# A change to a kernel

A Trainium2 kernel in Tile. Each change is traced through the code before it is run; then its result is given, and at the end why.

## The inputs

From the reference program:

~~~python
D_MODEL = 1024
BATCH = 1
SEQ = 256
DEPTH = 2
N_META = 16
CHUNK = 128
D_MIX = D_MODEL
RET_HEADS = 4
RET_DK = 128
RET_DV = 128
RET_WIDTH = RET_HEADS * RET_DV
RET_THETA = 10000.0
DIFF_HEADS = 4
DIFF_D = 64
DIFF_DV = 2 * DIFF_D
DIFF_WIDTH = DIFF_HEADS * DIFF_DV
ROPE_THETA = 500000.0
ROPE_DIMS = DIFF_D // 4
D_FF = 2816
EPS = 1e-6
IN_SIZES = (
    RET_HEADS * RET_DK,
    RET_HEADS * RET_DK,
    RET_WIDTH,
    RET_WIDTH,
    DIFF_HEADS * 2 * DIFF_D,
    DIFF_HEADS * 2 * DIFF_D,
    DIFF_WIDTH,
)
D_IN = sum(IN_SIZES)
DEPTH_2 = 1
GRID_W = 64
CTX_LEN = 256
HEAD_DIM = 64
A_WIDTH = D_MODEL // 4
A_HEADS = A_WIDTH // HEAD_DIM
A_CHUNK = 128
B_WIDTH = D_MODEL // 2
B_HEADS = B_WIDTH // HEAD_DIM
B_KV_HEADS = 2
B_GROUP = B_HEADS // B_KV_HEADS
B_KV_WIDTH = B_KV_HEADS * HEAD_DIM
Q_BLOCK = 128
ROPE_AXIS_DIM = HEAD_DIM // 2
ROPE_BASE = 10000.0
C_WIDTH = D_MODEL // 4
C_HEADS = C_WIDTH // HEAD_DIM
C_CHUNK = 64
MIX_WIDTH = A_WIDTH + B_WIDTH + C_WIDTH
def setup_inputs(seed=0):
    out = dict(first_inputs(seed))
    for name, value in second_inputs(seed + 1).items():
        if name != "x":
            out[name + "_2"] = value
    return out
def setup_inputs(seed=0):
    import zlib
    import numpy as np
    out = dict(_drawn_inputs(seed))
    spreads = {}
    factors = {'ctx_2': 3.681,
     'norm1_w_2': 8.0,
     'b_s_2': 8.0,
     'q_norm_w_2': 8.0,
     'k_norm_w_2': 8.0,
     'hgrn_norm_w_2': 8.0,
     'norm2_w_2': 6.037,
     'b_grp_2': 7.973,
     'b_exp_2': 26.775}
    for name, (base, spread) in spreads.items():
        noise = np.random.default_rng([zlib.crc32(name.encode()), seed]).standard_normal(out[name].shape)
        drawn = base * np.exp(spread * noise) if base else spread * noise
        out[name] = __import__('jax').numpy.asarray(drawn.astype(out[name].dtype))
    for name, factor in factors.items():
        out[name] = (out[name] * factor).astype(out[name].dtype)
    return out
~~~

## The kernel

This version passes the check below. Parts that the changes do not touch are left out, as marked.

~~~python
import itertools
import math
from contextlib import ExitStack
import numpy as np
import concourse.bass as bass
import concourse.tile as tile
from concourse import mybir
F32 = mybir.dt.float32
F32R = mybir.dt.float32r
I32 = mybir.dt.int32
AF = mybir.ActivationFunctionType
ALU = mybir.AluOpType
AX = mybir.AxisListType
PSUM = bass.MemoryType.PSUM
P = 128
D = 1024
KC = D // P
SEQ = 256
# ... lines 19 to 33 left out
    cos_r = np.repeat(np.cos(fr), 2, axis=1).T
    sin_r = np.repeat(np.sin(fr), 2, axis=1).T.copy()
    sin_r[0::2] *= -1
    r = 16
    inv = f(500000.0) ** (-np.arange(0, r, 2, dtype=f) / f(r))
    fd = (pos[:, None] * inv[None, :]).astype(f)
    emb = np.concatenate([fd, fd], axis=1)
    cos_d = np.ones((64, T), f)
    sin_d = np.zeros((64, T), f)
    cos_d[:r] = np.cos(emb).T
    sin_d[:r] = np.sin(emb).T
    sin_d[:r // 2] *= -1
    cos_d = np.concatenate([cos_d, cos_d])
    sin_d = np.concatenate([sin_d, sin_d])
    return np.concatenate([cos_r, sin_r, cos_d, sin_d], axis=1).astype(f)
PARTNER = ([i ^ 1 for i in range(32)], [i ^ 8 if i < 16 else i for i in range(32)])
def _decay():
    f = np.float32
    lg = np.log(f(1.0) - f(2.0) ** (f(-5.0) - np.arange(HEADS, dtype=f))).astype(f)
    rel = np.arange(T, dtype=f)[None, :] - np.arange(P, dtype=f)[:, None]
    out = np.zeros((P, HEADS, T), f)
    scale = f(P ** -0.5)
    for h in range(HEADS):
        out[:, h] = np.where(rel >= 0, np.exp(lg[h] * np.maximum(rel, 0)), 0).astype(f) * scale
    return out.reshape(P, HEADS * T)
def _tri():
    i = np.arange(P)
    return np.where(i[None, :] <= i[:, None], 0.0, -1e30).astype(np.float32)
def _sum_matrices():
    u = np.arange(P)[:, None]
    t = np.arange(P)[None, :]
    fs, bs_ = [], []
    for lv in range(LEVELS):
        bs = 2 << lv
        mid = (t // bs) * bs + bs // 2
        right = t >= mid
        f = np.where(right, (u >= mid) & (u <= t), (u > t) & (u < mid))
        b = np.where(right, (u >= mid) & (u < t), (u >= t) & (u < mid))
        r = right[0]
        fs.append(np.concatenate([f[:, ~r], f[:, r]], axis=1))
        bs_.append(np.concatenate([b[:, r], b[:, ~r]], axis=1))
    fs.append(u <= t)
    bs_.append(u >= t)
    out = []
    for i in range(0, LEVELS + 1, 2):
        out += fs[i:i + 2] + bs_[i:i + 2]
    out += [u > t, u < t]
    return np.concatenate(out, axis=1).astype(np.float32)
def _level_masks():
    s_ = np.arange(P)[:, None]
    t = np.arange(P)[None, :]
    out = []
    for lv in range(LEVELS):
        bs = 2 << lv
        out.append((s_ // bs == t // bs) & (s_ // (bs // 2) != t // (bs // 2)))
    return np.concatenate(out, axis=1).astype(np.int32)
def _axial_tables():
    f = np.float32
    row = np.repeat(np.arange(4), 64).astype(f)
    col = np.tile(np.arange(64), 4).astype(f)
    inv = (f(1.0) / (f(10000.0) ** (np.arange(0, 32, 2, dtype=f) / f(32)))).astype(f)
    ang = np.stack([row[:, None] * inv, col[:, None] * inv], axis=1)
    cos, sin = np.cos(ang), np.sin(ang)
    c = np.stack([cos, cos], axis=2).reshape(SEQ, 64)
    s_ = np.stack([-sin, sin], axis=2).reshape(SEQ, 64)
    both = np.stack([c, s_]).reshape(2, 2, P, 64).transpose(2, 0, 1, 3)
    return np.ascontiguousarray(both.reshape(P, 256)).astype(f)
def _router_constants():
    iota = np.broadcast_to(np.arange(64, dtype=np.float32), (P, 64))
    rev = np.broadcast_to(np.concatenate([np.arange(4, 0, -1), np.arange(32, 0, -1)]).astype(np.float32), (P, 36))
    before = (np.arange(P)[:, None] < np.arange(P)[None, :]).astype(np.float32)
    return np.concatenate([iota, rev, before], axis=1)
LEVELS = 7
NORM_K = 2
WARM = 24
LATE = 1
SETS = 1
T2 = 6
NPAIR = 16
CAP = 64
# ... lines 114 to 120 stand in the diff
    ("rcst", _router_constants),
    ("axial", _axial_tables),
    ("tab", _rotation_tables),
    ("decay", _decay),
    ("tri", _tri),
    ("ident", lambda: np.eye(P, dtype=np.float32)),
]
PF = {}
def _pf_layout():
    o = 0
    for name, n in (("f1n0", 8), ("f1n1", 8), ("mxn0", 8), ("mxn1", 8), ("f2n0", 8), ("f2n1", 8),
                    ("fin", 8), ("n1w", 8), ("gn0", 4), ("gn1", 4), ("sub0", 1), ("sub1", 1),
                    ("c", 8), ("cctx", 8), ("hgw", 1), ("n2w", 8)):
        PF[name] = (o, n)
        o += n
    return o
PF_N = _pf_layout()
class Kernel:
    def __init__(self, ctx, tc, A):
        self.ctx = ctx
        self.tc = tc
        self.nc = tc.nc
        self.A = A
    def pool(self, name, bufs=1, space=None, stack=None):
        kw = {"reuse_waits": "tile"} if space is None else {"space": space}
        if space is PSUM:
            kw["reuse_waits"] = "tile"
        return (stack or self.ctx).enter_context(self.tc.tile_pool(name=name, bufs=bufs, **kw))
    def setup(self):
        nc = self.nc
        cp = self.cp = self.pool("consts")
        self.pf = cp.tile([P, PF_N], F32, name="pf")
        self.ident = cp.tile([P, P], F32, name="ident")
        self.ones = cp.tile([P, P], F32, name="ones")
        nc.gpsimd.memset(self.ones, 1.0)
        self.ones_r = cp.tile([P, P], F32R, name="ones_r")
        nc.vector.tensor_copy(self.ones_r, self.ones)
        self.inv_d = cp.tile([P, 1], F32, name="inv_d")
        nc.gpsimd.memset(self.inv_d, 1.0 / D)
        self.mhalf = cp.tile([P, 32], F32, name="mhalf")
        nc.gpsimd.memset(self.mhalf, -0.5)
        self.eps_col = cp.tile([P, 1], F32, name="eps_col")
        nc.gpsimd.memset(self.eps_col, EPS)
        self.blk64 = cp.tile([P, P], F32, name="blk64")
        nc.gpsimd.memset(self.blk64, 0.0)
        for r in (slice(0, 64), slice(64, 128)):
            nc.gpsimd.memset(self.blk64[r, r], 1.0 / 64)
        self.ps = self.pool("ps", space=PSUM)
        self.dp = self.pool("dram", space=bass.MemoryType.DRAM)
        self.wp = self.pool("wp")
        pp = self.pool("pp")
        self.pp = pp
        self.hT = pp.tile([P, KC, T], F32, name="hT", tag="hT")
        self.g2row = pp.tile([P, D], F32, name="g2row")
        self.gp = self.pool("gp")
        xT = self.A["xT"].rearrange("(k p) t -> p k t", p=P)
        nc.sync.dma_start(self.pf, self.A["pf"])
        for k in range(0, KC, 2):
            eng = nc.sync if k % 4 else nc.scalar
            eng.dma_start(self.hT[:, k:k + 2], xT[:, k:k + 2])
        nc.scalar.dma_start(self.ident, self.A["ident"])
        nc.scalar.preload_act_table_set("silu_and_others") if SETS else None
        ps = self.aux("warm")
        for _ in range(WARM):
            nc.tensor.matmul(ps[:, :P], self.ones, self.ones, start=True, stop=True)
    def pfc(self, name, k=0):
        o, _ = PF[name]
        return self.pf[:, o + k:o + k + 1]
    def rsqrt(self, out, ms):
        n = ms.free_size() if hasattr(ms, "free_size") else int(np.prod(ms.shape[1:]))
        e = self.mhalf[:ms.shape[0], :n]
        self.nc.gpsimd.tensor_tensor(out, ms, e, op=ALU.pow)
    def load_w(self, src, n, cols=256):
        raw = self.wp.tile([P, n, cols], F32, name="raw", tag="raw", bufs=3)
        self.nc.sync.dma_start(raw, src)
        return raw
    def load_first(self, *srcs):
        raws = [self.wp.tile([P, KC, 256], F32, name="raw", tag="raw", bufs=3) for _ in srcs]
        for c in range(2):
            cs = slice(c * P, c * P + P)
# ... lines 201 to 241 left out
        ps = self.aux("nrm")
# ... lines 243 to 263 left out
        return self.ps.tile([P, 512], F32, name=name, tag="mm", bufs=3)
    def pbank(self, name, tag):
        return self.ps.tile([P, 512], F32, name=name, tag=tag, bufs=1)
    def aux(self, name):
        return self.pbank(name, "ot")
    def ffn(self, l, nm, T0):
        nc, N = self.nc, T - T0
        A = self.A
# ... lines 272 to 330 left out
    def mix(self, l, T0):
# ... lines 332 to 349 left out
        def start(work):
            if next(work, 0) is None:
                live.append(work)
        def step():
            now, live[:] = list(live), []
            live[:0] = [w for w in now if next(w, 0) is None]
# ... lines 356 to 359 left out
        def project(col0, n, use):
            for c2 in range(n // 2):
                raw = self.load_w(w_in[:, :, col0 + c2 * 256:col0 + c2 * 256 + 256], KC)
                for c in range(2):
# ... lines 364 to 372 left out
                    if work is not None:
# ... lines 374 to 599 left out
        sm = self.sm
# ... lines 601 to 700 left out
    def modulation(self):
# ... lines 702 to 760 left out
        self.iota, self.rev, self.before = cst[:, 0:64], cst[:, 64:100], cst[:, 100:100 + P]
# ... lines 762 to 767 left out
        ps = self.aux("cb")
# ... lines 769 to 791 left out
        ps = self.aux("cn")
# ... lines 793 to 810 left out
        ps = self.aux("rb")
# ... lines 812 to 823 left out
        nc, sm = self.nc, self.sm
# ... lines 825 to 838 left out
        ps = self.aux("fn")
# ... lines 840 to 858 left out
        ps = self.bank("tok", tag)
        pv = ps.rearrange("p (a b) -> p a b", a=2)
        for tt in range(2):
# ... lines 862 to 881 left out
        lf = self.sm.tile([P, 2, 256], F32, name="glf", tag="t2", bufs=T2)
        nc.vector.scalar_tensor_tensor(lf, z, 0.0, a, op0=ALU.min, op1=ALU.subtract)
        hi, lo = out
        nc.scalar.activation(hi, lf, AF.Copy)
        nc.vector.tensor_tensor(lo, lf, hi.bitcast(F32), op=ALU.subtract)
        k = self.xp.tile([P, 2, 256], F32, name="k" + name, tag="gk" + name[1])
        nc.vector.tensor_tensor(k, lf, z, op=ALU.subtract)
        nc.scalar.activation(k, k, AF.Exp)
        return hi, lo, k
    def head_rstd(self, src, n, bufs=2):
# ... lines 892 to 904 left out
        for tt in range(2):
# ... lines 906 to 913 left out
        for tt in range(2):
# ... lines 915 to 925 left out
        self.xq = self.pool("xq")
# ... lines 927 to 930 left out
    def mixer(self, stop):
        nc, A, xp, sm = self.nc, self.A, self.xp, self.sm
# ... lines 933 to 965 left out
        xh = self.xq.tile([P, KC, SEQ], F32R, name="xhi", tag="xhi")
# ... lines 967 to 1006 left out
        lf = self.xq.tile([P, 2, 2, 2, 256], F32R, name="lf", tag="lf")
# ... lines 1008 to 1020 left out
        rec = self.xq.tile([P, 4, 2, 256], F32, name="rec", tag="rec")
# ... lines 1022 to 1051 left out
        for q in range(4):
            xg = sm.tile([P, 2, SEQ], F32, name="xg", tag="t2", bufs=T2)
            for k in range(2):
                nc.gpsimd.tensor_scalar(xg[:, k], h(2 * q + k), self.pfc("fin", 2 * q + k), None, op0=ALU.mult)
            pt = self.bank("xtp", "tp")
            for tt in range(2):
                for k in range(2):
                    nc.tensor.transpose(pt[:, (2 * tt + k) * P:(2 * tt + k + 1) * P], xg[:, k, tt * P:(tt + 1) * P],
# ... lines 1060 to 1063 left out
        qs = self.xq.tile([P, 8, SEQ], F32, name="qs", tag="qs")
# ... lines 1065 to 1091 left out
        yh = self.gp.tile([P, KC, SEQ], F32R, name="yh", tag="ga")
        yl = self.gp.tile([P, KC, SEQ], F32R, name="yl", tag="gb")
# ... lines 1094 to 1108 left out
        nc.scalar.activation(yh[:, 0:2], pv, AF.Copy)
        nc.vector.tensor_tensor(yl[:, 0:2], pv, yh[:, 0:2].bitcast(F32), op=ALU.subtract)
# ... lines 1111 to 1121 left out
        ps = score_tile()
        for tt in range(2):
# ... lines 1124 to 1158 left out
        for tt, w2, m, kk in ((0, (fh, fl), m_sx, kfT[:, :, t0]), (1, (bh, bl), m_px, kbT[:, :, t1])):
# ... lines 1160 to 1182 left out
        for tt, stat, mov in ((0, wk[0], a1), (1, wk[1], a0)):
# ... lines 1184 to 1202 left out
        po = self.bank("oms", "po")
# ... lines 1204 to 1209 left out
        nc.scalar.activation(yh[:, 6:8], rr, AF.Copy)
        nc.vector.tensor_tensor(yl[:, 6:8], rr, yh[:, 6:8].bitcast(F32), op=ALU.subtract)
        pTs = self.xq.tile([P, 2, 4, SEQ], F32, name="pT", tag="xlo")
        for c in range(4):
            kv = c // 2
            for p in range(2):
                r = slice(64 * p, 64 * p + 64)
                pT = pTs[:, p]
                for tt in range(2):
# ... lines 1219 to 1232 left out
                    nc.scalar.activation(pT[:, :, tt * P:(tt + 1) * P], pt.rearrange("p (j i) -> p j i", j=4), AF.Copy)
# ... lines 1234 to 1238 left out
            nc.scalar.activation(yh[:, 2 + c], py[:, :SEQ], AF.Copy)
            nc.vector.tensor_tensor(yl[:, 2 + c], py[:, :SEQ], yh[:, 2 + c].bitcast(F32), op=ALU.subtract)
# ... lines 1241 to 1245 left out
        def out_part(tt, ws, ks):
            for k in ks:
                for b2 in range(2):
                    hi, lo = [w[:, k % 2] for w in ws[k // 2 % 2][b2]]
                    s, out = slice(tt * P, tt * P + P), pss[tt][b2]
                    nc.tensor.matmul(out, yh[:, k, s], hi, start=k == 0, stop=False)
                    nc.tensor.matmul(out, yl[:, k, s], hi, start=False, stop=False)
                    nc.tensor.matmul(out, yh[:, k, s], lo, start=False, stop=k == 5)
# ... lines 1254 to 1256 left out
                raw = self.wp.tile([P, 4, 512], F32, name="raw", tag="raw", bufs=3)
# ... lines 1258 to 1264 left out
        for tt in range(2):
# ... lines 1266 to 1271 left out
        if stop == "mixer":
            nc.sync.dma_start(A["d_x2"].rearrange("(a p) d -> p a d", p=P), self.xtok)
            for i, t in enumerate((yh, yl)):
                nc.gpsimd.dma_start(A["d_y%d" % i].rearrange("(k p) t -> p k t", p=P), t.bitcast(F32))
    def moe(self):
        nc, tc, A = self.nc, self.tc, self.A
        with ExitStack() as s:
            self.late = self.pool("late", stack=s)
            self.ep = ep = self.pool("ep", stack=s)
# ... lines 1281 to 1284 left out
            self.ring = (one(self.pp, "hT") + [raw] + one(self.xq, "sA", "sB", "lf", "xhi")
                         + one(self.xq, "rec", "qs", "xlo", "att") + [raw] * 2 + [whl] * 4 + one(self.gp, "gb")
                         + one(self.mw, *["e%d" % i for i in range(MW)]))
# ... lines 1288 to 1290 left out
    def loads(self, g):
        src = [tuple(self.A[n][0, 2 * g + j] for n in self.names) for j in range(2)]
        return list(self.weights(src, self.ring, g == NPAIR - 1))
    def pairs(self):
        end = NPAIR - 1
        ws = self.loads(0)
        cur = self.picked(0)
# ... lines 1298 to 1300 left out
        for g in range(NPAIR):
# ... lines 1302 to 1310 left out
            h = self.late.tile([P, 512], F32, name="h", tag="h", bufs=1)
            self.nc.scalar.activation(h, ph, AF.Silu)
            ph = self.mm("ph1")
            for kk in range(2):
                self.first(ph, cur, ws[2 + kk], kk)
            self.nc.vector.tensor_tensor(h, h, ph, op=ALU.mult)
            due = [slice(0, 512), slice(512, 1024)] if prev else []
            if g < end:
                nxt = self.picked(2 * (g + 1))
                self.tokens(nxt, range(KC))
            elif due:
                self.combine(prev, due.pop(0))
            pt = self.turned(h)
            if due:
                self.combine(prev, due.pop(0))
            hT = self.turned_out(pt)
            py = self.ps.tile([P, 2, 512], F32, name="py", tag="sc", bufs=1)
            if prev:
                cur["yh"], cur["yl"] = prev["yh"], prev["yl"]
            elif g:
                self.outputs(cur)
            if g < end:
                self.last(py, hT, ws[4], cur, 0, slice(0, 512))
                if due:
                    self.combine(prev, due.pop(0))
                flush = g + 1 == OVERFLOW
                if not flush:
                    self.slots(nxt, self.gate_te[:, :, 2 * g + 2:2 * g + 4])
                self.last(py, hT, ws[5], cur, 1, slice(0, 512))
                prev = cur
                if flush:
                    for n in range(2):
                        self.combine(prev, slice(512 * n, 512 * n + 512))
                    ws = self.loads(g + 1)
                    self.overflow()
                    prev = None
                cur = nxt
                continue
            due = []
            for n in range(2):
                for c in (slice(a, b) for a, b in zip(CUTS[True][n], CUTS[True][n][1:])):
                    self.last(py, hT, ws[4 + n], cur, n, c)
                    due.append(slice(512 * n + c.start, 512 * n + c.stop))
                    if len(due) > 1:
                        self.combine(cur, due.pop(0), True)
            self.combine(cur, due.pop(0), True)
    def overflow(self):
        nc, tc, A = self.nc, self.tc, self.A
        ring = [place for place in self.ring[:-12] if place[2] == 1]
        own = ring.pop(0)
        assert len(ring) > 1
        with tc.If(nc.values_load(self.most[0:1, 0:1], min_val=0, max_val=SEQ) > CAP,
                   preferred_fallthrough_block=False):
            with tc.For_i(0, NPAIR, 1) as iv:
                rg = self.sm.tile([P, 2, 2, 2], F32, name="rg", tag="rg", bufs=1)
                for q in range(2):
                    nc.gpsimd.dma_start(rg[:, q], self.rg_dram[q, :, :, bass.ds(iv * 2, 2)])
                for r in range(1, SEQ // CAP):
                    t = own[0].tile([P, 10, P], F32, name="own", tag=own[1], bufs=1)
                    cur = self.picked(None, r, rg[:, 0], t)
                    self.tokens(cur, range(KC))
                    self.slots(cur, rg[:, 1])
                    src = [tuple(A[n][0, bass.ds(iv * 2 + j, 1)].rearrange("e a b -> (e a) b") for n in self.names)
                           for j in range(2)]
                    w = self.weights(src, ring)
                    h = self.late.tile([P, 512], F32, name="h", tag="h", bufs=1)
                    for i in range(2):
                        ps = self.mm("ph%d" % i)
                        for kk in range(2):
                            self.first(ps, cur, next(w), kk)
                        if i:
                            nc.vector.tensor_tensor(h, h, ps, op=ALU.mult)
                        else:
                            nc.scalar.activation(h, ps, AF.Silu)
                    hT = self.turned_out(self.turned(h))
                    self.outputs(cur)
                    py = self.ps.tile([P, 2, 512], F32, name="py", tag="sc", bufs=1)
                    for n in range(2):
                        self.last(py, hT, next(w), cur, n, slice(0, 512))
                        self.combine(cur, slice(512 * n, 512 * n + 512))
    def outputs(self, cur):
        cur["yh"] = self.late.tile([P, D], F32R, name="yh", tag="yh", bufs=1)
        cur["yl"] = self.late.tile([P, D], F32R, name="yl", tag="yl", bufs=1)
    def route(self):
        nc, A, ep, sm = self.nc, self.A, self.ep, self.sm
        rev = self.rev
        before = ep.tile([P, P], F32R, name="before")
        nc.vector.tensor_copy(before, self.before)
        self.h2 = self.gp.tile([P, 2, D], F32, name="h2", tag="ga")
# ... lines 1400 to 1406 stand in the diff
                    kk = 4 * q + k
                    nc.tensor.transpose(pt[:, k * P:(k + 1) * P], self.xtok[:, tt, kk * P:(kk + 1) * P], self.ident)
                nc.scalar.activation(xT[:, 4 * q:4 * q + 4], pt.rearrange("p (k t) -> p k t", k=4), AF.Copy)
            for k in range(KC):
                nc.tensor.matmul(pl[:, tt, :36], xT[:, k], self.wr[:, k], start=k == 0, stop=k == KC - 1)
        ss = ep.tile([P, 2, 5], F32, name="ss2")
        for b2 in range(2):
            t = self.late.tile([P, 512], F32, name="xq", tag="h", bufs=1)
            nc.scalar.activation(t, self.xtok[:, 0, b2 * 512:b2 * 512 + 512], AF.Square, accum_out=ss[:, 0, b2:b2 + 1])
        nc.vector.tensor_tensor(ss[:, 0, 2:3], ss[:, 0, 0:1], ss[:, 0, 1:2], op=ALU.add)
        nc.vector.tensor_scalar(ss[:, 0, 3:4], ss[:, 0, 2:3], 1.0 / D, EPS, op0=ALU.mult, op1=ALU.add)
        self.rsqrt(ss[:, 0, 4:5], ss[:, 0, 3:4])
        bs = ep.tile([P, 2, 6], F32, name="bs2")
        for b2 in range(2):
            nc.vector.bn_stats(bs[:, b2], self.xtok[:, 1, b2 * 512:b2 * 512 + 512])
        nc.vector.bn_aggr(ss[:, 1, 0:2], bs)
        nc.vector.scalar_tensor_tensor(ss[:, 1, 2:3], ss[:, 1, 0:1], ss[:, 1, 0:1], ss[:, 1, 1:2], op0=ALU.mult,
                                       op1=ALU.add)
        nc.vector.tensor_scalar(ss[:, 1, 3:4], ss[:, 1, 2:3], EPS, None, op0=ALU.add)
        self.rsqrt(ss[:, 1, 4:5], ss[:, 1, 3:4])
        for tt in range(2):
            r = ss[:, tt, 4:5]
            nc.vector.scalar_tensor_tensor(L[:, tt], pl[:, tt, :36], r, self.cb, op0=ALU.mult, op1=ALU.add)
        for tt in range(2):
            r = ss[:, tt, 4:5]
            nc.scalar.activation(self.h2[:, tt], self.xtok[:, tt], AF.Copy, scale=r)
        cnt = [0]
        def t(*dims):
            cnt[0] += 1
            return sm.tile([P, 2] + list(dims), F32, name="r%d" % cnt[0], tag="r%d" % cnt[0], bufs=1)
        tt_, pool = nc.vector.tensor_tensor, nc.gpsimd.tensor_tensor
        per_group = lambda a: a[:, :, :, None].to_broadcast([P, 2, 4, 8])
        Lg, Le = L[:, :, 0:4], L[:, :, 4:36].rearrange("p a (g e) -> p a g e", g=4)
        rg, re = rev[:, None, 0:4].to_broadcast([P, 2, 4]), rev[:, 4:36].rearrange("p (g e) -> p g e", g=4)
        gmx, g2, sg = t(1), t(1), t(4)
        nc.vector.tensor_reduce(gmx[:, :, 0], Lg, axis=AX.X, op=ALU.max)
        tt_(sg, Lg, gmx.to_broadcast([P, 2, 4]), op=ALU.is_equal)
        tt_(sg, sg, rg, op=ALU.mult)
        nc.vector.tensor_reduce(g2[:, :, 0], sg, axis=AX.X, op=ALU.max)
        tt_(sg, sg, g2.to_broadcast([P, 2, 4]), op=ALU.is_equal)
        def first_max(x):
            mx, o, m2 = t(4), t(4, 8), t(4)
            nc.vector.tensor_reduce(mx, x, axis=AX.X, op=ALU.max)
            tt_(o, x, per_group(mx), op=ALU.is_equal)
            for a in range(2):
                tt_(o[:, a], o[:, a], re, op=ALU.mult)
            nc.vector.tensor_reduce(m2, o, axis=AX.X, op=ALU.max)
            tt_(o, o, per_group(m2), op=ALU.is_equal)
            return o, mx
        o1, m1 = first_max(Le)
        em = t(4, 8)
        nc.vector.scalar_tensor_tensor(em, o1, -1e38, Le, op0=ALU.mult, op1=ALU.add)
        o2, m2 = first_max(em)
        tt_(em, o1, o2, op=ALU.add)
        M = sm.tile([P, 2, 32], F32R, name="M", tag="M", bufs=1)
        tt_(M.rearrange("p a (g e) -> p a g e", g=4), em, per_group(sg), op=ALU.mult)
        pr = self.pbank("rk", "po").rearrange("p (a e) -> p a e", a=4)
        nc.tensor.matmul(pr[:, 0, :32], before, M[:, 0], start=True, stop=True)
        nc.tensor.matmul(pr[:, 1, :32], before, M[:, 1], start=True, stop=False)
        nc.tensor.matmul(pr[:, 1, :32], self.ones_r, M[:, 0], start=False, stop=True)
        nc.tensor.matmul(pr[:, 2, :32], self.ones_r, M[:, 0], start=True, stop=False)
        nc.tensor.matmul(pr[:, 2, :32], self.ones_r, M[:, 1], start=False, stop=True)
        self.place = ep.tile([P, 2, 32], F32, name="place")
        none = em.rearrange("p a g e -> p a (g e)")
        nc.vector.tensor_scalar(none, M.bitcast(F32), 1.0, -1e4, op0=ALU.subtract, op1=ALU.mult)
        tt_(self.place, pr[:, 0:2, :32], none, op=ALU.add)
        ge, gs, gm = t(4), t(1), t(4)
        pool(ge, Lg, gmx.to_broadcast([P, 2, 4]), op=ALU.subtract)
        nc.scalar.activation(ge, ge, AF.Exp)
        nc.vector.tensor_reduce(gs[:, :, 0], ge, axis=AX.X, op=ALU.add)
        tt_(m2, m2, m1, op=ALU.subtract)
        nc.scalar.activation(m2, m2, AF.Exp)
        nc.vector.scalar_tensor_tensor(gm, m2, 1.0, gs.to_broadcast([P, 2, 4]), op0=ALU.add, op1=ALU.mult)
        nc.vector.reciprocal(gm, gm)
        tt_(gm, gm, sg, op=ALU.mult)
        tt_(m2, gm, m2, op=ALU.mult)
        self.gate_te = ep.tile([P, 2, 32], F32, name="gate_te")
        ga = self.gate_te.rearrange("p a (g e) -> p a g e", g=4)
        tt_(ga, o1, per_group(gm), op=ALU.mult)
        tt_(o2, o2, per_group(m2), op=ALU.mult)
        tt_(ga, ga, o2, op=ALU.add)
        mx = sm.tile([P, 1], F32, name="mxc", tag="mxc", bufs=1)
        nc.vector.tensor_reduce(mx, pr[:, 2, :32], axis=AX.X, op=ALU.max)
        mi = ep.tile([P, 1], I32, name="mi")
        nc.vector.tensor_copy(mi, mx)
        self.most = mi
        self.rg_dram = self.dp.tile([2, P, 2, 32], F32, name="rg_dram")
        for q, src in enumerate((self.place, self.gate_te)):
            nc.scalar.dma_start(self.rg_dram[q], src)
    def pin(self, ins):
        return self.tc.keep_in_program_order(ins)
    def picked(self, e0, r=0, place=None, room=None):
# ... lines 1499 to 1505 stand in the diff
                pr = sm.tile([P, 2], F32, name="plr", tag="plr", bufs=2)
                nc.vector.tensor_scalar(pr, pl, float(r * CAP), None, op0=ALU.subtract)
                pl = pr
# ... lines 1509 to 1515 stand in the diff
        for k in ks:
            ps = self.pbank("xgp", ("tp", "po")[k % 2])
            for tt in range(2):
                self.pin(nc.tensor.matmul(ps[:, :P], self.h2[:, tt, k * P:k * P + P], cur["pick"][:, tt],
                                          start=tt == 0, stop=tt == 1))
            o, sc, sh = cur["xg"][:, k], self.rc[:, k:k + 1], self.sh2[:, k:k + 1]
            if k % 2:
                nc.vector.tensor_scalar(o, ps[:, :P], sc, sh, op0=ALU.mult, op1=ALU.add)
            else:
                nc.scalar.activation(o, ps[:, :P], AF.Identity, bias=sh, scale=sc)
    def slots(self, cur, gate):
        nc, pick = self.nc, cur["pick"]
        pt = self.pbank("pgt", "ot")
        for tt in range(2):
            self.pin(nc.tensor.transpose(pt[:, tt * P:(tt + 1) * P], pick[:, tt], self.ident))
        for tt in range(2):
            for j in range(2):
# ... lines 1533 to 1539 stand in the diff
    def first(self, ps, cur, w, kk):
        for k in range(4):
            for j in range(2):
                hj = slice(CAP * j, CAP * j + CAP)
                self.pin(self.nc.tensor.matmul(ps[hj], cur["xg"][:, 4 * kk + k, hj], w[j][:, k], start=kk + k == 0,
                                               stop=kk == 1 and k == 3))
    def turned(self, h):
        pt = self.pbank("hTp", "ot")
        for f in range(4):
            self.pin(self.nc.tensor.transpose(pt[:, f * P:(f + 1) * P], h[:, f * P:(f + 1) * P], self.ident))
        return pt
    def turned_out(self, pt):
        hT = self.late.tile([P, 4, P], F32, name="hTe", tag="hTe", bufs=1)
        pt = pt.rearrange("p (f s) -> p f s", f=4)
        self.nc.scalar.activation(hT[:, 0:2], pt[:, 0:2], AF.Copy)
        self.nc.vector.tensor_copy(hT[:, 2:4], pt[:, 2:4])
        return hT
    def last(self, py, hT, w, cur, n, c):
        for k in range(4):
            for j in range(2):
                hj = slice(CAP * j, CAP * j + CAP)
                self.pin(self.nc.tensor.matmul(py[hj, n, c], hT[:, k, hj], w[j][:, k, c], start=k == 0, stop=k == 3))
# ... lines 1562 to 1568 stand in the diff
        nc.vector.tensor_tensor(yl, y, yh.bitcast(F32), op=ALU.subtract)
    def combine(self, cur, ns, end=False):
        nc = self.nc
        for tt in range(2):
            po = self.pbank("po", ("tp", "po")[tt])[:, :ns.stop - ns.start]
            for i, w in enumerate(("yh", "yl")):
                self.pin(nc.tensor.matmul(po, cur["pT"][:, tt * P:(tt + 1) * P], cur[w][:, ns], start=i == 0,
                                          stop=i == 1))
            nc.vector.tensor_tensor(self.xtok[:, tt, ns], self.xtok[:, tt, ns], po, op=ALU.add)
            if end:
                eng = nc.sync if tt else nc.scalar
                eng.dma_start(self.A["out"][0, tt * P:(tt + 1) * P, ns], self.xtok[:, tt, ns])
    def load(self, aps, ring, row, col, rows=(0, 4), cols=(0, 512)):
        ws = []
        for ap in aps:
            pool, tag, bufs = ring.pop(0)
            ring.append((pool, tag, bufs))
            ws.append(pool.tile([P, 4, 512], F32, name="ew", tag=tag, bufs=bufs))
        for k0, k1 in zip(rows, rows[1:]):
            for a, b in zip(cols, cols[1:]):
                for w, ap in zip(ws, aps):
                    self.nc.sync.dma_start(w[:, k0:k1, a:b], ap[row + k0 * P:row + k1 * P, col + a:col + b]
                                           .rearrange("(k p) f -> p k f", p=P))
        return ws
    def weights(self, src, ring, end=False):
        for i in range(2):
            for kk in range(2):
                yield self.load([s[i] for s in src], ring, kk * 512, 0, (0, 2, 4) if end else (0, 4))
        for n in range(2):
            yield self.load([s[2] for s in src], ring, 0, n * 512, cols=CUTS[end][n])
def body(tc, A, stop=None, skip1=False):
    with ExitStack() as ctx:
        k = Kernel(ctx, tc, A)
        k.setup()
        k.block1(stop, skip1)
        if stop is None or isinstance(stop, str):
            k.block2(stop)
        if stop is None:
            k.moe()
def host_arrays(inputs):
    g = {n: np.ascontiguousarray(np.asarray(a)) for n, a in inputs.items()}
    cols = lambda v: np.ascontiguousarray(v.reshape(-1, P).T)
    f = {}
    f["xT"] = np.ascontiguousarray(np.concatenate([g["meta_tokens"], g["x"][0]], axis=0).T)
    for n in ("ffn1_w_gate", "ffn1_w_up", "ffn1_w_down", "w_in", "w_out", "ffn2_w_gate", "ffn2_w_up",
              "ffn2_w_down"):
        f[n] = g[n]
    parts = {"f1n0": g["ffn1_norm"][0], "f1n1": g["ffn1_norm"][1], "mxn0": g["mix_norm"][0],
             "mxn1": g["mix_norm"][1], "f2n0": g["ffn2_norm"][0], "f2n1": g["ffn2_norm"][1],
             "fin": g["final_norm"], "n1w": g["norm1_w_2"][0], "gn0": g["ret_gn_w"][0],
             "gn1": g["ret_gn_w"][1], "sub0": g["diff_subln_w"][0], "sub1": g["diff_subln_w"][1],
             "c": g["c_2"][0], "cctx": g["c_ctx_2"],
             "hgw": np.concatenate([g["hgrn_norm_w_2"][0], g["hgrn_norm_w_2"][0]]), "n2w": g["norm2_w_2"][0]}
    f["pf"] = np.concatenate([cols(parts[n]) for n in PF], axis=1)
    lv = np.stack([g["diff_lambda_q1"], g["diff_lambda_q2"], g["diff_lambda_k1"], g["diff_lambda_k2"]], axis=1)
    f["lamv"] = np.ascontiguousarray(np.broadcast_to(lv.reshape(1, -1), (P, lv.size)))
    f["ctxT"] = np.ascontiguousarray(g["ctx_2"][0].T)
    f["w_sT"] = np.ascontiguousarray(g["w_s_2"][0].transpose(2, 0, 1).reshape(P, 4 * P))
    wide = lambda v: np.broadcast_to(v.reshape(1, -1), (P, v.size))
    f["pb"] = np.ascontiguousarray(np.concatenate(
        [wide(g["q_norm_w_2"]), wide(g["k_norm_w_2"]), g["b_s_2"][0].T, wide(g["b_grp_2"]), wide(g["b_exp_2"])],
        axis=1))
    f["w_route"] = np.ascontiguousarray(np.concatenate([g["w_grp_2"][0], g["w_exp_2"][0]], axis=1))
    for n in ("w_mod_2", "b_mod_2", "w_in_2", "w_out_2", "w1_2", "w3_2", "w2_2"):
        f[n] = g[n]
    for n, make in CONSTS:
        f[n] = make()
    return f
def kernel(**inputs):
    import concourse.bacc as _bacc
    from concourse.bass_utils import run_bass_kernel_spmd as _run
    nc = _bacc.Bacc("TRN2", target_bir_lowering=False, num_devices=1)
    arrays, A = {}, {}
    for name, a in host_arrays(inputs).items():
        arrays["in_%s_dram" % name] = a
        A[name] = nc.dram_tensor("in_%s_dram" % name, a.shape, mybir.dt.from_np(a.dtype), kind="ExternalInput").ap()
    A["out"] = nc.dram_tensor("out_0_dram", (1, SEQ, D), F32, kind="ExternalOutput").ap()
    with tile.TileContext(nc) as tc:
        body(tc, A)
    r = _run(nc, [arrays], core_ids=[0])
    return r.results[0]["out_0_dram"]
~~~

## The check

Each version is built for the chip and then run in the instruction-level simulator with its race detector on. The run must end, and the outputs must be finite and agree with the reference within bounds. A version can fail by a data race, a semaphore race, a deadlock, NaN or inf, wrong values, a read of memory that it has not written, or a refusal by the build. The simulator fills memory that was never written with NaN and refuses most reads of bytes that still belong to an earlier tile. Tile gives a tile its slot at its first write; tiles of one tag take their slots in the order in which the code first writes them, while other ready work may be reordered; a deadlock over slots is found when the kernel is built.

## Change 1, to the kernel above

~~~diff
--- before.py
+++ after.py
@@ -114,7 +114,7 @@
 CUTS = {True: ((0, 256, 512), (0, 256, 512)), False: ((0, 512), (0, 512))}
 ORD = (((0, 1, 6, 7),), ((2, 3), (4,), (5,)))
 OVERFLOW = 15
-MW = 2
+MW = 3
 CONSTS = [
     ("sums", _sum_matrices),
     ("lmask", _level_masks),
@@ -1400,7 +1400,8 @@
         L = sm.tile([P, 2, 36], F32, name="L", tag="L", bufs=1)
         pl = self.mm("lg").rearrange("p (a e) -> p a e", a=2)
         for tt in range(2):
-            xT = sm.tile([P, KC, P], F32, name="x2T", tag="xg", bufs=2)
+            pool, tag = ((sm, "xg"), (self.late, "yh"))[tt]
+            xT = pool.tile([P, KC, P], F32, name="x2T", tag=tag, bufs=1)
             for q in range(2):
                 pt = self.pbank("x2p", ("tp", "ot")[q])
                 for k in range(4):
@@ -1499,7 +1500,7 @@
         nc, sm = self.nc, self.sm
         if place is None:
             place = self.place[:, :, e0:e0 + 2]
-        pick = sm.tile([P, 2, P], F32, name="pick", tag="pick", bufs=2) if room is None else room[:, KC:]
+        pick = sm.tile([P, 2, P], F32, name="pick", tag="pick", bufs=1) if room is None else room[:, KC:]
         for tt in range(2):
             pl = place[:, tt]
             if r:
@@ -1509,7 +1510,7 @@
             nc.vector.tensor_tensor(pick[:, tt].rearrange("p (e s) -> p e s", s=CAP),
                                     pl[:, :, None].to_broadcast([P, 2, CAP]),
                                     self.iota[:, None, :].to_broadcast([P, 2, CAP]), op=ALU.is_equal)
-        xg = sm.tile([P, KC, P], F32, name="xg", tag="xg", bufs=2) if room is None else room
+        xg = sm.tile([P, KC, P], F32, name="xg", tag="xg", bufs=1) if room is None else room
         return {"pick": pick, "xg": xg}
     def tokens(self, cur, ks):
         nc = self.nc
@@ -1533,7 +1534,7 @@
                 hj = slice(CAP * j, CAP * j + CAP)
                 self.pin(nc.tensor.matmul(pt[hj, SEQ:SEQ + 1], pick[:, tt, hj], gate[:, tt, j:j + 1], start=tt == 0,
                                           stop=tt == 1))
-        cur["pT"] = self.late.tile([P, SEQ], F32R, name="pT", tag="pT", bufs=2)
+        cur["pT"] = self.late.tile([P, SEQ], F32R, name="pT", tag="pT", bufs=1)
         nc.scalar.activation(cur["pT"], pt[:, :SEQ], AF.Copy)
         cur["gs"] = self.late.tile([P, 1], F32, name="gs", tag="gs", bufs=2)
         nc.scalar.activation(cur["gs"], pt[:, SEQ:SEQ + 1], AF.Copy)
@@ -1562,7 +1563,7 @@
         self.weighed(py, cur, n, c)
     def weighed(self, py, cur, n, c):
         nc, ns = self.nc, slice(512 * n + c.start, 512 * n + c.stop)
-        y = self.late.tile([P, 512], F32, name="y", tag="y", bufs=1)[:, :c.stop - c.start]
+        y = self.late.tile([P, 512], F32, name="y", tag="h", bufs=1)[:, :c.stop - c.start]
         yh, yl = cur["yh"][:, ns], cur["yl"][:, ns]
         nc.vector.scalar_tensor_tensor(y, py[:, n, c], cur["gs"], self.g2row[:, ns], op0=ALU.mult, op1=ALU.mult)
         nc.scalar.activation(yh, y, AF.Copy)
~~~

### Trace

1. The diff, hunk by hunk.
 - `MW = 2` becomes 3: one more name, `e2`, in `one(self.mw, ...)`, so one more ring place for a [P,4,512] F32 tile, 8192 bytes per partition.
 - `route`: `x2T` ([P,8,128] F32, 4096 bytes) takes tag `xg` of `sm` for tt 0 and tag `yh` of `late` for tt 1, each with bufs=1; a local name `pool` appears.
 - `picked`: `pick` (1024 bytes) goes from 2 buffers to 1.
 - `picked`: `xg` (4096 bytes) goes from 2 buffers to 1.
 - `slots`: `pT` ([P,256] F32R, 1024 bytes) goes from 2 buffers to 1.
 - `weighed`: `y` (2048 bytes) moves from its own tag to `h` of `late`, bufs=1.

2. Space. Added: 8192. Removed: 4096 (`xg`) + 1024 (`pick`) + 1024 (`pT`) + 2048 (`y`) = 8192. The net is 0 bytes while all these pools are open together. The lines that open `mw` are left out, so the peak at an earlier point cannot be formed.

3. The ring. Its places are: hT 1, raw 1, sA/sB/lf/xhi 4, rec/qs/xlo/att 4, raw 2, whl 4, gb 1, e0..e2 3, giving 20 (19 before). A pair pops 6 loads x 2 = 12 places. Does `overflow` still find enough places? It runs after `ws = self.loads(g + 1)` with g + 1 = 15, so 16 x 12 = 192 pops have been made and 192 mod 20 = 12. The list then starts at place 12, and `self.ring[:-12]` is whl x4, gb, e0, e1, e2. Even if every whl place has more than one buffer (the line is left out), the filter leaves gb, e0, e1, e2. `own` is gb, three remain, and `assert len(ring) > 1` holds.
 Those eight places were last popped at 172..179, which belong to pair 14 (168..179). Its last reader, `self.last(py, hT, ws[5], ...)`, is written before `overflow`. `own` needs 10*128*4 = 5120 bytes, and gb holds `yl` of 8192. In the loop `next(w)` is lazy: the second load takes e2 and e0, and e0's readers in the first `first` call are already written. This closes.

4. `x2T`. For tt 0 the `xg` slot is written by the ACT copies and read by eight matmuls into `pl`; the next tile of the tag is written later, in `tokens`. For tt 1 the `yh` slot is 4096 bytes, like `yh` itself ([P,1024] F32R), and `weighed` writes that later. The local `pool` is rebound by `tt_, pool = nc.vector.tensor_tensor, nc.gpsimd.tensor_tensor` before `pool(ge, ...)` uses it. No fault here.

5. `pick` with one slot. `pick` of pair g+1 is first written by `nxt = self.picked(2 * (g + 1))`. Readers of pair g's `pick` are `tokens` and `slots`, which for g = 1..14 were written in trip g-1. For pair 0 the calls are in left-out lines, but `last` in trip 0 uses `cur["gs"]`, which only `slots` sets. For pair 15 `slots` is skipped at the flush, while `overflow` uses `room[:, KC:]` and takes no `pick` slot. The slot is free whenever the next pair asks for it, provided pair 0's `slots` call stands before `picked`, which the left-out lines decide.

6. `xg` with one slot. All `self.first(...)` calls of pair g are written before `self.tokens(nxt, range(KC))` writes the next `xg`. The ACT and VectorE writes wait for those matmuls, which wait only on weights and the `xg` already written. This closes.

7. `y` under tag `h`. The order of first writes in a trip is h(g), y(g,0), y(g,1), then h(g+1). h(g) is last read by the transposes of `turned(h)`, before `last`. Each `y` is last read by the subtract into `yl`, before the next tile. At the last trip four `y` pieces follow one another in the same way. No cycle arises from this tag.

8. `pT` with one slot. Who reads pair g's `pT`, and when? `slots` sets it; `combine` reads it in `nc.tensor.matmul(po, cur["pT"][:, tt * P:(tt + 1) * P], ...)`, called in the ordinary trips as `combine(prev, ...)`, one trip after the pair was `cur`.
 - Trip 0: `prev` is empty, so `due = []` and no combine is written. pT(0) already exists, as step 5 showed through `gs`. Then `self.slots(nxt, ...)` for pair 1 requests pT(1). Then `prev = cur`, pair 0.
 - Trip 1: `due` has two slices. After `pt = self.turned(h)` the first `combine(prev, ...)` reads pT(0); after `last` on ws[4] the second reads it again. Then `slots` requests pT(2).
 So pT(1) is first written in trip 0, before both reads of pT(0) in trip 1. Two tiles are live at once, and 2 was the exact need; the tag now has 1.

9. Can the scheduler get round this by running the combine of pair 0 before the copy into pT(1)? The copy `nc.scalar.activation(cur["pT"], pt[:, :SEQ], AF.Copy)` must wait until pT(0) is released, and the release depends on all accessors, hence on the combine matmuls of trip 1. Those matmuls go through `self.pin(...)`, whose body is `keep_in_program_order`. In the pinned TensorE order the transposes of `turned` in trip 1 come before them.
 `turned` takes `self.pbank("hTp", "ot")`, and `pbank` gives bufs=1. The tile before it in tag `ot` is `pgt` of `slots` for pair 1, which is not released until its reader, the blocked pT(1) copy, has run.
 The chain is closed: the pT(1) copy waits for combine(0); combine(0) is pinned behind the trip-1 `turned`; `turned` waits for bank `ot`; bank `ot` waits for the pT(1) copy.

10. Is there another way out? An early release of pT(0) would need no later accessor, but both combine calls of trip 1 are accessors. A second `ot` bank does not exist. Moving `turned` behind combine is barred by the pin, and even without the bank, `pgt` precedes `hTp` in its tag. The cycle does not depend on timing and is met with the second pair. Nor can stale bytes be read instead, because the slot is never handed over while pT(0) has readers left.

11. `overflow` with one `pT`: each round calls `slots(cur, ...)`, then `combine(cur, ...)` in the same round, so one slot would serve there. Before it, at the flush, both combines of pair 14 are written. The trouble is in the ordinary trips only.

12. Weighing. The ring, `xg`, `x2T` and `y` close on the printed lines, and `pick` does if pair 0's `slots` call stands before `picked`, with space unchanged in sum. The `pT` cut does not close: a single slot has to hold two pairs' tiles across the trip boundary, and the pinned order with the one-buffer `ot` bank makes a cycle on every schedule. Since slots are given out while the kernel is built, the build should report a deadlock over the `pT` slot, at pair 1 in trip 0. A space refusal from where `mw` is opened is only a remote alternative.

Verdict before the run: it deadlocks (chance of passing: 3 in 100).

### Result

The version deadlocked.

~~~text
DeadlockException: Deadlock detected!
Tile pT_14831 (needed by I-14832, InstActivation from kernel.py::1538) is waiting for a slot of tag 'pT' (without tag= or offset=, a tile's tag is its name) of pool 'late' (bufs=1); all of that tag's slots are held by pT_14743.
Tile pick_15065 (needed by I-15066, InstTensorTensor from kernel.py::1510) is waiting for a slot of tag 'pick' (without tag= or offset=, a tile's tag is its name) of pool 'es' (bufs=1); all of that tag's slots are held by pick_14908.
Tile hTp_14944 (needed by I-14945, InstMatmult from kernel.py::1550) is waiting for a slot of tag 'ot' of pool 'ps' (bufs=1); all of that tag's slots are held by pgt_14824.
Tile ew_15169 (needed by I-15171, InstDMACopy from kernel.py::1591) is waiting for a slot of tag 'hT' of pool 'pp' (bufs=1); all of that tag's slots are held by ew_14863.
Tile ew_15170 (needed by I-15172, InstDMACopy from kernel.py::1591) is waiting for a slot of tag 'raw' of pool 'wp' (bufs=3); all of that tag's slots are held by ew_14864, ew_15016, ew_15017.
Tile ew_15173 (needed by I-15175, InstDMACopy from kernel.py::1591) is waiting for a slot of tag 'sA' of pool 'xq' (bufs=1); all of that tag's slots are held by ew_14867.
Tile ew_15174 (needed by I-15176, InstDMACopy from kernel.py::1591) is waiting for a slot of tag 'sB' of pool 'xq' (bufs=1); all of that tag's slots are held by ew_14868.
Tile ew_15177 (needed by I-15179, InstDMACopy from kernel.py::1591) is waiting for a slot of tag 'lf' of pool 'xq' (bufs=1); all of that tag's slots are held by ew_15004.
Tile ew_15178 (needed by I-15180, InstDMACopy from kernel.py::1591) is waiting for a slot of tag 'xhi' of pool 'xq' (bufs=1); all of that tag's slots are held by ew_15005.
Tile ew_15181 (needed by I-15183, InstDMACopy from kernel.py::1591) is waiting for a slot of tag 'rec' of pool 'xq' (bufs=1); all of that tag's slots are held by ew_15008.
[cut]
~~~

## Trying a fix

Steps 8 and 9 found it: pT_14831 waits at line 1538 on pT_14743, hTp_14944 on pgt_14824. A repair must supply a second `pT` slot and, to keep step 2's space sum, 1024 bytes: `before`, `L` and `M` can use slots idle during `route`.

~~~diff
--- before.py
+++ after.py
@@ -1395,8 +1395,8 @@
         nc, A, ep, sm = self.nc, self.A, self.ep, self.sm
         rev = self.rev
-        before = ep.tile([P, P], F32R, name="before")
+        before = sm.tile([P, P], F32R, name="before", tag="pick", bufs=1)
         nc.vector.tensor_copy(before, self.before)
         self.h2 = self.gp.tile([P, 2, D], F32, name="h2", tag="ga")
-        L = sm.tile([P, 2, 36], F32, name="L", tag="L", bufs=1)
+        L = self.late.tile([P, 2, 36], F32, name="L", tag="yl", bufs=1)
         pl = self.mm("lg").rearrange("p (a e) -> p a e", a=2)
         for tt in range(2):
@@ -1460,5 +1460,5 @@
         o2, m2 = first_max(em)
         tt_(em, o1, o2, op=ALU.add)
-        M = sm.tile([P, 2, 32], F32R, name="M", tag="M", bufs=1)
+        M = self.late.tile([P, 2, 32], F32R, name="M", tag="hTe", bufs=1)
         tt_(M.rearrange("p a (g e) -> p a g e", g=4), em, per_group(sg), op=ALU.mult)
         pr = self.pbank("rk", "po").rearrange("p (a e) -> p a e", a=4)
@@ -1535,5 +1535,5 @@
                 self.pin(nc.tensor.matmul(pt[hj, SEQ:SEQ + 1], pick[:, tt, hj], gate[:, tt, j:j + 1], start=tt == 0,
                                           stop=tt == 1))
-        cur["pT"] = self.late.tile([P, SEQ], F32R, name="pT", tag="pT", bufs=1)
+        cur["pT"] = self.late.tile([P, SEQ], F32R, name="pT", tag="pT", bufs=2)
         nc.scalar.activation(cur["pT"], pt[:, :SEQ], AF.Copy)
         cur["gs"] = self.late.tile([P, 1], F32, name="gs", tag="gs", bufs=2)
~~~

Pair 1's `pT` gets its own slot, so `pgt` drains and `turned` proceeds. The second slot costs 1024 bytes; moving `before` (512), `L` (288) and `M` (256) saves 1056 if no left-out line uses their old tags. Their last readers stand in `route`, before `pick`, `yl` and `hTe` are first written. The remaining risks are where `mw` is opened and the left-out `slots` call for pair 0; both look small. Chance of passing: 85 in 100.

The patched version passed the check.

The pass confirms the two-buffer `pT` with `MW = 3` and the other cuts kept; it was not run on a chip. The patch cures the fault and gives up only the `pT` cut among the cuts. Whether moving `before`, `L` and `M` was needed was not tested alone. The forecast made the 1056-byte saving conditional on left-out tags; the run does not measure it. The try says that a repair must supply a second `pT` slot, which is too strict: had both `combine` calls for a pair been written before the next pair's `slots`, one slot would have been enough for that tag, as step 11 found in `overflow`.

## Why change 1 failed

The deciding rule comes from the code: a tag needs as many slots as it has tiles that must be live at once, and a reader that is pinned behind earlier instructions of its engine cannot move ahead of them to free one. In the ordinary trips each `pT` is read a trip later by `combine(prev, ...)`, after the next pair's `pT` is first written. Before the change, bufs=2 covered both tiles.

On a chip. The build stops while the instructions are being ordered, so no program exists and nothing reaches a chip.

The trace in hindsight. The forecast was right, for the right cause. Step 8 found the two live `pT` tiles, and step 9 decided the case by closing the ring through `pin` and the `ot` bank. Step 9 names one reader of `pgt`; the `gs` copy is the other, and the ring closes all the same. Step 10 is wrong to count the order of `pgt` and `hTp` in their tag as a bar of its own: `pgt` is already written when the build stops, and `hTp` is held only because `pgt` keeps the single slot. Step 6 is wrong that the matmuls of `first` wait only on weights and `xg`: they also need a PSUM slot, and `self.pin` keeps them behind earlier pinned matmuls. The cut of `xg` stays in the patched version, which passed, so this makes no second fault. The recounts hold: 8192 bytes added against 4096 + 1024 + 1024 + 2048 removed, 20 ring places, 192 mod 20 = 12. Step 3 took the worst case for the unprinted `whl` buffer counts, step 5 rested on an unprinted `slots` call for pair 0, and step 2 left the peak at `mw` open. The patched version keeps `MW`, `pick`, `xg`, `x2T` and `y` as changed, so it settles the first two for the check. It also moves `before`, `L` and `M` to other tags, so it does not settle the peak of the failing version. The wait on `pick` in the message follows from the blocked ring; it is no second fault.

To carry over. When a change cuts a tag to n buffers, find the last reader of each tile and check whether it is written after the first write of the n-th tile after it. If it is, see whether a chain of pinned order, data dependencies and other full tags puts that reader behind the blocked write.
